# A change to a kernel

A Trainium2 kernel in raw Bass. Each change is traced through the code before it is run; then its result is given, and at the end why.

## The inputs

From the reference program:

~~~python
D_MODEL = 1024
BATCH = 1
SEQ = 256
DEPTH = 2
N_A_LAYERS = DEPTH // 2
N_B_LAYERS = DEPTH - N_A_LAYERS
EXPAND = 2
D_A = EXPAND * D_MODEL
POOL_WINDOWS = (2, 4, 8, 16)
N_POOL_GROUPS = len(POOL_WINDOWS)
POOL_GW = D_A // N_POOL_GROUPS
ATTN_PAIRS = ((128, 1), (512, 4), (2048, 16))
N_GROUPS = len(ATTN_PAIRS)
N_HEADS = 16
HEAD_DIM = D_MODEL // N_HEADS
D_B = N_HEADS * HEAD_DIM
BLK = 128
DN_ALPHA = (2 * DEPTH) ** 0.25
DN_BETA = (8 * DEPTH) ** -0.25
LN_EPS = 1e-5
NEG_INF = -1e30
GRID_W = 64
CTX_LEN = 256
HEAD_DIM_2 = 64
ROPE_THETA = 10000.0
ROPE_FREQS = HEAD_DIM_2 // 4
Q_BLOCK = 128
A_HEADS = 8
A_KV_HEADS = 2
B_HEADS = 4
B_V_DIM = 2 * HEAD_DIM_2
C_HEADS = 8
C_KV_HEADS = 2
C_WINDOW = 128
D_HEADS = 8
NA_ROWS = 8
NA_COLS = 16
EVEN_SPLITS = (A_HEADS * HEAD_DIM_2, A_KV_HEADS * HEAD_DIM_2, A_KV_HEADS * HEAD_DIM_2,
               2 * B_HEADS * HEAD_DIM_2, 2 * B_HEADS * HEAD_DIM_2, B_HEADS * B_V_DIM)
IN_WIDTH = sum(EVEN_SPLITS)
EPS = 1e-6
def setup_inputs(seed=0):
    out = dict(first_inputs(seed))
    for name, value in second_inputs(seed + 1).items():
        if name != "x":
            out[name + "_2"] = value
    return out
def setup_inputs(seed=0):
    import zlib
    import numpy as np
    out = dict(_drawn_inputs(seed))
    spreads = {}
    factors = {'scale_a': 3.795,
     'qk_norm_a_2': 8.0,
     'diff_subln_2': 6.116,
     'sink_c_2': 8.0,
     'rpb_d_2': 8.0}
    for name, (base, spread) in spreads.items():
        noise = np.random.default_rng([zlib.crc32(name.encode()), seed]).standard_normal(out[name].shape)
        drawn = base * np.exp(spread * noise) if base else spread * noise
        out[name] = __import__('jax').numpy.asarray(drawn.astype(out[name].dtype))
    for name, factor in factors.items():
        out[name] = (out[name] * factor).astype(out[name].dtype)
    return out
~~~

## The kernel

This version passes the check below. Parts that the changes do not touch are left out, as marked.

~~~python
from contextlib import ExitStack
import concourse.bass as bass
import numpy as np
from concourse import mybir
F32 = mybir.dt.float32
F32R = mybir.dt.float32r
I32 = mybir.dt.int32
ALU = mybir.AluOpType
ACT = mybir.ActivationFunctionType
AX_X = mybir.AxisListType.X
P = 128
D = 1024
# ... lines 13 to 15 left out
NW = 512
# ... lines 17 to 38 left out
ITEMS_KEPT = 8
# ... lines 40 to 42 left out
MODS = {
    ('k', 0, 0): [(0, 0), (0, 1)],
    ('side', 0): [(0, 2), (0, 3)],
    ('side', 1): [(0, 4), (0, 5)],
    ('side', 2): [(0, 6), (0, 7)],
    ('side', 3): [(0, 8), (0, 9), (0, 10), (0, 11)],
# ... lines 49 to 55 stand in the diff
def side_steps():
    placed = []
    for qr in range(4):
        mods = [("mod",) + m for m in MODS["side", qr]]
        if qr < 3:
# ... lines 61 to 68 left out
def plan_units():
# ... lines 70 to 84 left out
        src, idx, first = {"k": ("w_kv", (), 0), "q": ("w_in_b", (0,), 0), "v": ("w_kv", (), NG)}[what]
        units.append(Unit((what, qr, g), 8, QW, [(src, idx, 0, (first + g) * D + qr * QW)]))
    for what in "kqv":
# ... lines 88 to 91 left out
    for _, step in side_steps():
        if step[0] == "mod":
# ... lines 94 to 98 left out
    for l in range(2):
        std(("q2", l, 0), "w_in_2", (l,), 0, 0)
        units.append(Unit(("k2", l, 0), 8, 256, [("w_in_2", (l,), 0, 512)]))
        std(("q2", l, 1), "w_in_2", (l,), 0, 768)
        std(("k2", l, 1), "w_in_2", (l,), 0, 1280)
        std(("v2", l, 1), "w_in_2", (l,), 0, 1792)
        for n in range(2):
            std(("out2", l, n), "w_out_2", (l,), 0, n * NW)
        for j in range(9):
            if j < 8:
                std(("in", l, j), "w_mlp_in_2", (l,), 0, j * NW)
            if j:
                units.append(Unit(("out", l, j - 1), 4, NW,
# ... lines 112 to 118 stand in the diff
            for layer, j in MODS.get(("turn",) + u.name[1:], []):
                std(("mod", layer, j), "w_mod_2", (layer,), 0, j * NW)
    w = 0
# ... lines 122 to 130 left out
LOW_ON_GPSIMD = [("mod",) + m for name, ms in MODS.items() for m in ms
                 if name not in (("q2", 1, 0), ("side", 0), ("side", 1), ("side", 2))]
def low_on_gpsimd(w):
    name = SPLIT[w].name
    return name in LOW_ON_GPSIMD or (name[0] != "mod" and w > 1 and w % 2 == 0)
def constants():
# ... lines 137 to 151 left out
    inv = (np.float32(10000.0) ** (-np.arange(16, dtype=np.float32) / np.float32(16))).astype(np.float32)
    ang = pos[..., None] * inv
# ... lines 154 to 166 left out
def plan_stage():
    slot, before = {}, {}
    for l in range(2):
        for part in range(2 - l):
            tiles = [("q", l, part, t) for t in range(4 if l == 0 else 2)] + [("k", l, part, t) for t in range(4)]
            for n, key in enumerate(tiles):
                slot[key] = n % 3
                before[key] = (tiles[n - 3][0] + "turn",) + tiles[n - 3][1:] if n >= 3 else None
    return slot, before
STAGE, STAGE_BEFORE = plan_stage()
class Counts:
# ... lines 178 to 180 left out
    def did(self, sem, *labels):
        n = self.now[sem] = self.now.get(sem, 0) + 1
        for label in labels:
            assert label not in self.marks, label
            self.marks[label] = (sem, n)
        return self.sems[sem], 1
# ... lines 187 to 191 left out
    def after(self, *label):
        if self.known is None:
            return self.sems["tensor"], 1
        sem, n = self.known.marks[label]
        return self.sems[sem], n
# ... lines 197 to 202 left out
def build(nc, T, out, counts):
    did, after = counts.did, counts.after
    with ExitStack() as ctx:
# ... lines 206 to 239 left out
        hss = tile(ctx, "hss", [P, 3, 8])
        hrs = tile(ctx, "hrs", [P, 3, 8])
        nmax = tile(ctx, "nmax", [P, ITEMS_KEPT, 2])
        rsum = tile(ctx, "rsum", [P, ITEMS_KEPT, 2])
        rinv = tile(ctx, "rinv", [P, ITEMS_KEPT, 2])
        esink = tile(ctx, "esink", [P, ITEMS_KEPT])
        lam = tile(ctx, "lam", [P, 4])
# ... lines 247 to 268 left out
        mix = tile(ctx, "mix", [P, 4, D])
# ... lines 270 to 280 left out
        subtmp = tile(att, "subtmp", [P, NW])
# ... lines 282 to 374 left out
        def _(pe):
            mm = nc.tensor.matmul
            last = {}
            turn = [0, 0]
            state = {"banks": list(range(8))}
            def job(*label, side=0):
# ... lines 381 to 383 left out
                if b in last:
                    pe.wait_ge(*after("read", *last[b]))
# ... lines 386 to 437 left out
            def mod(l, j, side=0):
                u = UNIT[("mod", l, j)]
                o = job("mod", l, j, side=side)
                if l == 0 and j == 0:
                    pe.wait_ge(*after("cond"))
                for k in range(KD):
                    wait_weights(u, k)
                    mm(o[0:4, :], condp[:, k, :], whalf(whi, u, k, 0, NW), start=k == 0, stop=False)
                    ins = mm(o[0:4, :], condp[:, k, :], whalf(wlo, u, k, 0, NW), start=False, stop=k == KD - 1)
                ins.then_inc(*did("tensor", ("mod", l, j), ("used", u.n)))
# ... lines 448 to 457 left out
            def mods_before(name):
                for m in MODS.get(name, []):
                    mod(*m)
# ... lines 461 to 540 left out
                            by_feature(UNIT[step[:3]], step[:3], 0, S if step[0] == "q2" else 2 * S, tiles=[step[3]], side=1)
# ... lines 542 to 608 left out
            mods_before(("k", 0, 0))
            turn_features("f1", lambda t: hx[:, t, :], 2, [("ln", 0, 0), ("ln", 0, 1)])
            for what in "kq":
                for g in range(NG):
                    by_feature(UNIT[what, 0, g], (what, 0, g), 0, S, feat=("f1", 2) if (what, g) == ("k", 0) else None,
                               tiles=range(2))
# ... lines 615 to 623 left out
            for l in range(2):
                nt = 4 if l == 0 else 2
                mods_before(("q2", l, 0))
                mod_columns(l, 0)
                turn_features(("n1", l), lambda t: mix[:, t, :], 4, [("xn", l, 0, t) for t in range(4)])
                def turn_heads(what, part, tiles, ntile):
                    for t in tiles:
                        r = STAGE[(what, l, part, t)]
                        o = job(what + "turn", l, part, t)
                        pe.wait_ge(*after("staged", what, l, part, t))
                        off = 256 if what == "k" and part == 0 else 0
                        for j in range(ntile):
                            ins = nc.tensor.transpose(o[:, j * P:(j + 1) * P], EE[l][:, r, off + j * P:off + j * P + P], ident[:, :])
                        ins.then_inc(*did("tensor", (what + "turn", l, part, t)))
# ... lines 638 to 647 stand in the diff
                    if l == 0 and part == 0:
                        mod_columns(0, 1)
                        gate_rows(0)
                    beside = l == 1
                    if beside:
                        mod_columns(1, 1)
                        gate_rows(1)
                    if beside:
# ... lines 656 to 661 stand in the diff
                mods_before(("in", l, 0))
                turn_features(("n2", l), lambda t: mix[:, t, :], nt, [("xn", l, 1, t) for t in range(nt)])
                if l == 1:
# ... lines 665 to 721 left out
        def _(act):
            copy = nc.scalar.activation
# ... lines 724 to 729 left out
            def split_to(name, ahead=1):
                split_hi(act, last_split(name, ahead), st)
            def split_mods(name, i):
                if i < len(MODS.get(name, [])):
                    split_to(("mod",) + MODS[name][i])
            def src(*label):
                return ps[:, counts.bank(*label), :]
            def split_features(name, nt, tmp=None):
                per = 4 // nt
                for j in range(KD // per):
# ... lines 740 to 746 left out
                    copy(dst, got.rearrange("p (a b) -> p a b", a=per), ACT.Copy).then_inc(
                        *did("scalar", ("fhi", name, j)))
            def save_mod(l, j):
                act.wait_ge(*after("read", "mod", l, j))
                q = j % 4 * 32
                act.dma_start(modd[l, :, j * NW:(j + 1) * NW], modrow[q:q + 4, :]).then_inc(
                    loads[f"modsave{j % 4}"], 16)
            act.wait_ge(loads["cond"], 16)
            copy(cond[:, :, :], cond[:, :, :], ACT.Silu).then_inc(*did("scalar", ("silu",)))
            act.wait_ge(*after("silu"))
            copy(condp[:, :, 0:2], cond[:, :, :], ACT.Copy).then_inc(*did("scalar", ("cond high",)))
# ... lines 758 to 760 left out
            for g in range(4):
                split_to(("gate", g))
                for e in range(4):
                    act.wait_ge(*after("gate", g, e))
                    copy(sgate[:, g * 4 + e, :], src("gate", g, e)[:, 0:S], ACT.Silu).then_inc(
                        *did("scalar", ("sgate", g * 4 + e), ("read", "gate", g, e)))
            def u_copy(g):
                split_to(("u", g))
                for t in range(XT):
# ... lines 770 to 772 left out
                    copy(utok[:, t, :], src("u", g, t), ACT.Copy).then_inc(
                        *did("scalar", ("utok", g, t), ("read", "u", g, t)))
            def pooled_hi(g):
                for c in range(0, 4, 2):
                    act.wait_ge(*after("pooled", g, c))
                    copy(phi[:, c:c + 2, :], src("pooled", g, c).rearrange("p (a b) -> p a b", a=2), ACT.Copy).then_inc(
                        *did("scalar", ("phi", g, c)))
            def y_hi(g):
                for e in range(4):
                    act.wait_ge(*after("ymul", g * 4 + e))
                    copy(yhi[:, g * 4 + e, :], sgate[:, g * 4 + e, :], ACT.Copy).then_inc(
# ... lines 784 to 802 left out
            def root(out_, in_, n, e, *label):
                copy(out_, in_, ACT.Sqrt, scale=1.0 / n, bias=eps[:, e:e + 1]).then_inc(*did("scalar", label))
            for t in range(XT):
                split_mods(("k", 0, 0), t)
                act.wait_ge(*after("var", 0, t))
                root(rstd[:, t:t + 1], mv[:, t, 1:2], 1, 1, "root", "ln", 0, t)
            for m in MODS[("k", 0, 0)]:
                save_mod(*m)
            split_features("f1", 2, (-1, 0))
            def exps(i, it):
# ... lines 813 to 816 left out
                if kind in "AB":
                    if i >= 3:
                        act.wait_ge(*after("t", items[i - 3], 0))
                    for j, n in parts:
                        labels = [("read", "s", it, j)]
# ... lines 822 to 825 left out
                        copy(e[:, i % 3, j * 512:j * 512 + n], src("s", it, j)[:, 0:n], ACT.Exp,
                             bias=nmax[:, i % ITEMS_KEPT, j:j + 1], accum_out=rsum[:, i % ITEMS_KEPT, j:j + 1]).then_inc(*did("scalar", *labels))
                    return
                n = kt * P
                if kind == "C":
                    copy(esink[:, i % ITEMS_KEPT:i % ITEMS_KEPT + 1], sinkr[:, h:h + 1], ACT.Exp, bias=nmax[:, i % ITEMS_KEPT, 0:1]).then_inc(
                        *did("scalar", ("esink", it)))
                copy(e[:, i % 3, 0:n], e[:, i % 3, 0:n], ACT.Exp, bias=nmax[:, i % ITEMS_KEPT, 0:1],
                     accum_out=rsum[:, i % ITEMS_KEPT, 0:1]).then_inc(*did("scalar", ("exp", it), ("probs", it)))
            def prob_copy(i, it):
                _, kt, _ = item_info(it)
                p = p1 if it[0] == "first" else PP[it[1]]
                for b in range(0, kt, 4):
# ... lines 839 to 842 left out
                    copy(p[:, i % 2, b * P:b * P + n], src("t", it, b)[:, 0:n], ACT.Copy).then_inc(
                        *did("scalar", ("pT", it, b), ("read", "t", it, b)))
            def projected_last(what, n):
                act.wait_ge(*after(what, 1, 1, n))
                dst = {"q2": qT_b[:, n, S:2 * S], "k2": kT_b[:, 2 + n, :], "v2": vv_b[:, n, P:P + NW]}[what]
                labels = [("vv", 1, 1, n)] if what == "v2" else [(what[0] + "T", 1, 1, t) for t in range(4)] if n == 3 else []
                copy(dst, src(what, 1, 1, n)[:, 0:S if what == "q2" else NW], ACT.Copy,
                     scale=QSCALE if what == "q2" else 1.0).then_inc(*did("scalar", ("read", what, 1, 1, n), *labels))
            def projected(what, qr, g, n):
                if what in ("q2", "k2", "v2"):
                    projected_last(what, n)
                    return
                act.wait_ge(*after(what, qr, g, n))
                dst = {"k": kT1[:, qr % 2, g * 2 + n, :], "q": qT1[:, qr % 2, g * 2 + n, :], "v": v1[:, qr % 2, n, g, :]}[what]
                copy(dst, src(what, qr, g, n)[:, 0:QW], ACT.Copy, scale=QSCALE if what == "q" else 1.0).then_inc(
                    *did("scalar", (what + "1", qr, g, n), ("read", what, qr, g, n)))
            def attend(items, mods, steps=()):
                for i in range(len(items) + 3):
                    if i < len(items):
                        exps(i, items[i])
                    for m in mods_at(i, items, mods):
                        split_to(("mod",) + m)
                    for at, step in steps:
                        if at == i and first_of_unit(step):
                            split_to(first_of_unit(step))
                        if at == i and step[0] != "mod":
                            projected(*step)
                    if 0 <= i - 2 < len(items):
                        prob_copy(i - 2, items[i - 2])
                    for m in mods_at(i - 2, items, mods):
                        save_mod(*m)
                    for at, step in steps:
                        if at == i - 1 and step[0] == "mod":
                            save_mod(*step[1:])
# ... lines 877 to 898 left out
            for n in range(2):
                split_to(("gb", n))
                for t in range(XT):
                    act.wait_ge(*after("gb", n, t))
                    copy(gb[:, t, n * NW:(n + 1) * NW], src("gb", n, t), ACT.Silu).then_inc(
                        *did("scalar", ("gbs", n, t), ("read", "gb", n, t)))
# ... lines 905 to 914 left out
            def squares(label, t):
                copy(mix[:, t, :], H(t), ACT.Square, accum_out=sumsq[:, t:t + 1]).then_inc(*did("scalar", label))
            def half_square(l, which, t, n):
                if (t, n) != (0, 0):
                    act.wait_ge(counts.sems["scalar"], counts.now["scalar"])
                if which == 0:
                    act.wait_ge(*after("out2", l, n, t))
                    got = src("out2", l, n, t)
                elif l == 0:
                    act.wait_ge(*after("summed", t, n))
                    got = mix[:, t, n * NW:(n + 1) * NW]
# ... lines 926 to 928 left out
                copy(htmp[:, n, :], got, ACT.Square, accum_out=sumh[:, t, n:n + 1]).then_inc(
# ... lines 930 to 934 left out
            def stream_root(l, which, group):
                if which or l:
                    act.wait_ge(*after("resid", *((l, 0) if which else (0, 1)), group))
                for t in group:
                    squares(("sq", l, which, t), t)
                act.wait_ge(counts.sems["scalar"], counts.now["scalar"])
                t, n = group[0], len(group)
                root(rstd[:, t:t + n], sumsq[:, t:t + n], D, 0, "stream root", l, which, group)
            split_mods(("q2", 0, 0), 0)
            for t in range(XT):
                act.wait_ge(*after("var", 1, t))
                root(rstd[:, t:t + 1], mv[:, t, 1:2], 1, 1, "root", "ln", 1, t)
            def values_copy(l):
                split_to(("v2", l, 1))
                for t in range(4):
                    act.wait_ge(*after("v2", l, 1, t))
                    copy(VV[l][:, t, :], src("v2", l, 1, t), ACT.Copy).then_inc(
                        *did("scalar", ("vv", l, 1, t), ("read", "v2", l, 1, t)))
            for l in range(2):
                nt = 4 if l == 0 else 2
                groups = GROUPS[l]
                if l == 0:
                    for i, group in enumerate(STREAM_GROUPS):
# ... lines 958 to 963 left out
                        split_mods(("q2", 0, 0), i + 1)
# ... lines 965 to 970 left out
                for m in MODS[("q2", l, 0)]:
                    save_mod(*m)
# ... lines 973 to 977 left out
                if l == 0:
                    act.wait_ge(*after("lam sums"))
                    copy(lam[:, 0:2], lam[:, 0:2], ACT.Exp).then_inc(*did("scalar", ("lam exp",)))
                else:
                    act.wait_ge(*after(("n1", 1), 7))
                    act.dma_start(colmask, T["t_cols"]).then_inc(loads["bias"], 16)
                    for h0 in (0, 4):
                        for r in range(4):
# ... lines 986 to 988 left out
                            b = (hc[:, r // 2, :] if h0 else mix[:, XT + r // 2, :])[r % 2 * GRID:(r % 2 + 1) * GRID, :]
                            act.dma_start(b.rearrange("p (a b) -> p a b", b=GRID), rows).then_inc(loads["bias"], 16)
                for part in range(2 - l):
                    sets = (("q", range(nt)), ("k", range(4)))
                    for what, tiles in sets:
# ... lines 994 to 996 left out
                        for t in tiles:
                            key = (what, l, part, t)
                            a = src(what + "2", l, part, t)
# ... lines 1000 to 1005 stand in the diff
                            if normed:
                                copy(EE[l][:, STAGE[key], 512:512 + w], a[:, 0:w], ACT.Square).then_inc(
                                    *did("scalar", ("squared",) + key))
                            elif t >= XT and not small:
                                copy(EE[l][:, STAGE[key], 0:w], a[:, 0:w], ACT.Copy).then_inc(
                                    *did("scalar", ("staged",) + key, ("read", what + "2", l, part, t)))
                    split_mods(("turn", l, part), 0)
                    for what, tiles in sets:
                        n = 2 if what == "k" and part == 0 else 4
                        dst = (QT if what == "q" else KT)[l]
                        for t in tiles:
                            act.wait_ge(*after(what + "turn", l, part, t))
                            copy(dst[:, 0:n, t * P:t * P + P],
                                 src(what + "turn", l, part, t)[:, 0:n * P].rearrange("p (a b) -> p a b", a=n),
                                 ACT.Copy, scale=QSCALE if what == "q" else 1.0).then_inc(
                                *did("scalar", (what + "T", l, part, t), ("read", what + "turn", l, part, t)))
                    for m in MODS.get(("turn", l, part), []):
                        save_mod(*m)
                    if l == 0 and part == 0:
                        save_gates(0)
                    if l == 0 and part == 1:
                        values_copy(l)
                    items = items_second(l, part)
                    if l == 1:
# ... lines 1030 to 1035 stand in the diff
                split_features(("fo", l), nt)
                for n in range(2):
                    split_to(("out2", l, n))
# ... lines 1039 to 1041 left out
                for i in range(4):
# ... lines 1043 to 1049 left out
                    if i != 1 and i != 2:
                        split_mods(("in", l, 0), i and 1)
                for m in MODS.get(("in", l, 0), []):
                    save_mod(*m)
# ... lines 1054 to 1057 left out
                for j in range(9):
                    if j < 8:
                        split_to(("in", l, j))
                        for e in range(4):
# ... lines 1062 to 1065 left out
                            copy(htmp[:, e % 2, 0:nt * P], src("in", l, j, e)[:, 0:nt * P], ACT.Relu).then_inc(
                                *did("scalar", ("relu", l, j, e), ("read", "in", l, j, e)))
# ... lines 1068 to 1070 left out
                            copy(hhi[:, j % 2, e, 0:nt * P], htmp[:, e % 2, 0:nt * P], ACT.Copy).then_inc(
# ... lines 1072 to 1076 left out
                for i in range(4):
# ... lines 1078 to 1084 left out
                    if l == 0 and i >= 2:
                        split_mods(("q2", 1, 0), i - 2)
# ... lines 1087 to 1093 left out
        def _(dve):
            v = nc.vector
            st = [0]
            def split_to(name, ahead=1):
                split_lo(dve, v, last_split(name, ahead), st, False)
            def link(ins, *labels):
                ins.then_inc(*did("vector", *labels))
                dve.wait_ge(counts.sems["vector"], counts.now["vector"])
            def split_mods(name, i):
                if i < len(MODS.get(name, [])):
                    split_to(("mod",) + MODS[name][i])
            def src(*label):
                return ps[:, counts.bank(*label), :]
# ... lines 1107 to 1114 left out
            def modulate(name, nt, l, which, A=None, B=None):
                per = 4 // nt
                for j in range(KD // per):
# ... lines 1118 to 1126 left out
                    ins.then_inc(*did("vector", ("modulated", name, j), ("read", name, j)))
# ... lines 1128 to 1188 left out
            def layer_norm(i, name):
                for t in range(XT):
                    for n in range(2):
                        dve.wait_ge(*after("read", name, n, t))
# ... lines 1193 to 1195 left out
                before = ("q2", 0, 0) if i else ("k", 0, 0)
                split_mods(before, 0)
                for t in range(XT):
                    if i == 0:
                        split_mods(before, t + 1)
# ... lines 1201 to 1205 left out
            def mod_row(l, j):
                dve.wait_ge(*after("mod", l, j))
                if l or j > 3:
                    dve.wait_ge(loads[f"modsave{j % 4}"], 16 * (3 * l + j // 4))
                q = j % 4 * 32
                v.tensor_copy(modrow[q:q + 4, :], src("mod", l, j)[0:4, :]).then_inc(*did("vector", ("read", "mod", l, j)))
# ... lines 1212 to 1217 left out
            split_mods(("k", 0, 0), 1)
            for m in MODS[("k", 0, 0)]:
                mod_row(*m)
            dve.wait_ge(loads["lncol"], 16)
            modulate("f1", 2, -1, 0, lncol[:, 0, :], lncol[:, 1, :])
            def maxima(i, it):
# ... lines 1224 to 1226 left out
                if kind in "AB":
                    for j, n in parts:
                        ins = v.reduce_max(nmax[:, i % ITEMS_KEPT, j:j + 1], src("s", it, j)[:, 0:n], AX_X, negate=True)
# ... lines 1230 to 1235 left out
                if kind == "first":
                    n = parts[0][1]
                    for g in range(NG):
# ... lines 1239 to 1241 left out
                        if (t and g >= 1) or g == 2:
                            labels.append(("read", "s", it, bank))
# ... lines 1244 to 1248 left out
                else:
# ... lines 1250 to 1254 left out
                    link(v.tensor_copy(e[:, S:2 * S], a[:, S:2 * S]), ("read", "s", it, 0))
                ins = v.reduce_max(nmax[:, i % ITEMS_KEPT, 0:1], e[:, 0:kt * P], AX_X, negate=True)
                if kind == "C":
                    link(ins)
                    ins = v.tensor_tensor(nmax[:, i % ITEMS_KEPT, 0:1], nmax[:, i % ITEMS_KEPT, 0:1], nsink[:, h:h + 1], ALU.min)
                ins.then_inc(*did("vector", ("max", it)))
            def combine(i, it):
                _, kt, _ = item_info(it)
                n = kt * P
                e = EE[0][:, i % 3, :]
                dve.wait_ge(*after("exp", it))
                link(v.reciprocal(rinv[:, i % ITEMS_KEPT, :], rsum[:, i % ITEMS_KEPT, :]))
                link(v.tensor_scalar(rinv[:, i % ITEMS_KEPT, 1:2], rinv[:, i % ITEMS_KEPT, 1:2], lam[:, 3:4], None, ALU.mult))
                link(v.tensor_scalar(e[:, 512:512 + n], e[:, 512:512 + n], rinv[:, i % ITEMS_KEPT, 1:2], None, ALU.mult))
                v.scalar_tensor_tensor(out=e[:, 0:n], in0=e[:, 0:n], scalar=rinv[:, i % ITEMS_KEPT, 0:1], in1=e[:, 512:512 + n],
                                       op0=ALU.mult, op1=ALU.add).then_inc(*did("vector", ("probs", it)))
            def outputs(i, it):
                kind, l, h, t = it
                dve.wait_ge(*after("o", it))
                if kind != "B":
                    dve.wait_ge(*after("exp", it))
                    if kind == "C":
                        link(v.tensor_tensor(rsum[:, i % ITEMS_KEPT, 0:1], rsum[:, i % ITEMS_KEPT, 0:1], esink[:, i % ITEMS_KEPT:i % ITEMS_KEPT + 1], ALU.add))
                    link(v.reciprocal(rinv[:, i % ITEMS_KEPT, 0:1], rsum[:, i % ITEMS_KEPT, 0:1]))
                if kind == "first":
                    g = gb[:, t, (l * 4 + h) * DH:(l * 4 + h + 1) * DH]
                    dve.wait_ge(*after("gbs", l // 2, t))
                    v.scalar_tensor_tensor(out=g, in0=src("o", it)[:, 0:DH], scalar=rinv[:, i % ITEMS_KEPT, 0:1], in1=g,
                                           op0=ALU.mult, op1=ALU.mult).then_inc(*did("vector", ("gated", it), ("read", "o", it)))
                elif kind == "B":
                    link(v.tensor_copy(mix[:, t, NW + h * P:NW + (h + 1) * P], src("o", it)[:, 0:P]), ("read", "o", it))
                    if h == 3:
                        pair_norm(t)
                else:
                    at = (NW if kind == "D" else 0) + h * DH
                    v.tensor_scalar(mix[:, t, at:at + DH], src("o", it)[:, 0:DH], rinv[:, i % ITEMS_KEPT, 0:1], None, ALU.mult).then_inc(
                        *did("vector", ("read", "o", it), *([("mixed out", 1, t)] if kind == "D" and h == 7 else [])))
            def pair_norm(t):
                m = mix[:, t, NW:2 * NW].rearrange("p (h d) -> p h d", d=P)
                e = subtmp[:, :].rearrange("p (h d) -> p h d", d=P)
                link(v.tensor_tensor(e, m, m, ALU.mult))
                link(v.reduce_sum(hss[:, 0, 0:4], e, AX_X))
                rsqrt(hrs[:, 0, 0:4], hss[:, 0, 0:4], P, EPS)
                link(v.tensor_tensor(m, m, heads_view(hrs[:, 0, 0:4], (1, 4), (0, P)), ALU.mult))
                link(v.tensor_tensor(m, m, heads_view(sublng[:, :], (0, 4), (1, P)), ALU.mult), ("mixed out", 0, t))
            def attend(items, mods, steps=()):
                for i in range(len(items) + 4):
                    if i < len(items):
                        maxima(i, items[i])
                    for at, step in steps:
                        if at == i and first_of_unit(step):
                            split_to(first_of_unit(step))
                        if at == i and step[0] == "mod":
                            mod_row(*step[1:])
                    for m in mods_at(i - 1, items, mods):
                        split_to(("mod",) + m)
                        mod_row(*m)
                    if items[0][0] == "B" and 0 <= i - 1 < len(items):
                        combine(i - 1, items[i - 1])
                    if 0 <= i - 4 < len(items):
                        outputs(i - 4, items[i - 4])
            def mod_columns(l, r):
                n = 16 * (r + 1)
                dve.wait_ge(*after("modT", l, r))
                dve.wait_ge(loads["modb"], 16)
                dve.wait_ge(loads["normc"], 16)
                parts = src("modT", l, r)[:, 0:4 * n].rearrange("p (x a b) -> p x a b", x=2, a=2)
                link(v.tensor_tensor(modT[:, :, 0:n], parts[:, 0], heads_view(modb[:, l, 16 * r:], (0, 2), (1, n)), ALU.add))
                link(v.tensor_tensor(modT[:, :, 0:n], parts[:, 1], modT[:, :, 0:n], ALU.add), ("read", "modT", l, r))
# ... lines 1324 to 1333 left out
            def gate_rows(l):
# ... lines 1335 to 1337 left out
                v.tensor_copy(grow[:, :], src("grow", l)[0:32, 0:P]).then_inc(*did("vector", ("growc", l), ("read", "grow", l)))
# ... lines 1339 to 1357 left out
            def normed(l, which, group):
# ... lines 1359 to 1363 left out
                for t in group:
                    v.tensor_scalar(mix[:, t, :], H(t), rstd[:, t:t + 1], None, ALU.mult).then_inc(
                        *did("vector", ("xn", l, which, t)))
            def gated_half(l, which, t, n):
# ... lines 1368 to 1371 left out
                key = ("out2", l, n, t) if which == 0 else ("acc", t, n)
                v.tensor_tensor(mix[:, t, n * NW:(n + 1) * NW], src(*key), gates[:, vec, n * NW:(n + 1) * NW], ALU.mult).then_inc(
                    *did("vector", ("read",) + key, ("gated half", l, which, t, n)))
# ... lines 1375 to 1392 left out
            def stage(what, l, part, t):
# ... lines 1394 to 1413 left out
                read = ("read", what + "2", l, part, t)
                heads = lambda ap: ap.rearrange("p (h d) -> p h d", d=DH)
                if t < XT:
# ... lines 1417 to 1426 left out
                    link(ins, read)
                    if norm:
                        link(v.tensor_tensor(e[:, 0:w], e[:, 0:w], e[:, 512:512 + w], ALU.add))
                elif norm:
                    link(v.tensor_tensor(heads(e[:, 0:w]), heads(a[:, 0:w]), heads_view(qkg[:, i, :], (0, nh), (1, DH)), ALU.mult), read)
                if small:
# ... lines 1433 to 1438 left out
                    else:
                        v.tensor_copy(dst, dup(a[:, 0:w])).then_inc(*did("vector", ("staged",) + key, read))
# ... lines 1441 to 1446 left out
            for l in range(2):
                nt = 4 if l == 0 else 2
                groups = GROUPS[l]
                if l == 0:
                    for group in STREAM_GROUPS:
                        normed(0, 0, group)
                    split_mods(("q2", 0, 0), 1)
                mod_columns(l, 0)
                for m in MODS[("q2", l, 0)]:
                    mod_row(*m)
                if l == 0:
                    dve.wait_ge(loads["ropes"], 64)
                    for i in range(2):
                        v.tensor_tensor_reduce(lamrow[:, 2 * i, :], lamrow[:, 2 * i, :], lamrow[:, 2 * i + 1, :], 1.0, 0.0,
                                               ALU.mult, ALU.add, lam[:, i:i + 1]).then_inc(
                            *did("vector", *([("lam sums",)] if i else [])))
                modulate(("n1", l), 4, l, 0)
                if l == 0:
                    dve.wait_ge(*after("lam exp"))
                    link(v.tensor_tensor(lam[:, 2:3], lam[:, 1:2], lam[:, 0:1], ALU.subtract))
                    link(v.tensor_scalar(lam[:, 3:4], lam[:, 2:3], -LAM0, None, ALU.add))
# ... lines 1468 to 1478 left out
                for part in range(2 - l):
                    for what, tiles in (("q", range(nt)), ("k", range(4))):
                        split_to((what + "2", l, part))
                        for t in tiles:
                            stage(what, l, part, t)
                    for m in MODS.get(("turn", l, part), []):
                        split_to(("mod",) + m)
                        mod_row(*m)
# ... lines 1487 to 1491 left out
                    if l == 1:
                        mod_columns(1, 1)
# ... lines 1494 to 1499 stand in the diff
                    if n == 0:
                        for t in range(nt):
                            gated_half(l, 0, t, 0)
                for i in range(4):
# ... lines 1504 to 1506 left out
                            gated_half(l, 0, t, 1)
                    if 0 <= i - 1 < 2:
# ... lines 1509 to 1516 stand in the diff
                for j in range(9):
                    if j < 8:
# ... lines 1519 to 1523 left out
                    if j:
                        split_to(("out", l, j - 1))
                        if l == 0:
                            for n in range(2):
                                for t in range(nt):
                                    m = mix[:, t, n * NW:(n + 1) * NW]
                                    key = ("acc", j - 1, t, n)
                                    dve.wait_ge(*after(*key))
                                    if j > 1:
                                        dve.wait_ge(*after("read", "acc", j - 2, t, n))
# ... lines 1534 to 1536 left out
                                    ins.then_inc(*did("vector", ("read",) + key, *([("summed", t, n)] if j == 8 else [])))
# ... lines 1538 to 1540 left out
                for i in range(4):
# ... lines 1542 to 1550 left out
                    if l == 0 and i >= 2:
                        split_mods(("q2", 1, 0), i - 2)
        @block.gpsimd
        def _(pool):
            p = nc.gpsimd
            st = [0]
            def split_to(name, ahead=1):
                split_lo(pool, p, last_split(name, ahead), st, True)
# ... lines 1559 to 1566 left out
            def gain_shift(t, *label):
                h = hx[:, t, :]
                p.tensor_tensor(h, h, lnrow[:, 0, :], ALU.mult).then_inc(*did("pool"))
                pool.wait_ge(counts.sems["pool"], counts.now["pool"])
# ... lines 1571 to 1580 stand in the diff
            gain_shift(1, "ln", 1, 1)
            for l in range(2):
                nt = 4 if l == 0 else 2
                split_to(("q2", l, 0), 0)
                low_modulated(("n1", l), 4, l, 0)
                if l == 1:
                    split_to(("q2", 1, 1))
                    pool.wait_ge(loads["bias"], 16 * 9)
                    for n, b in enumerate((mix[:, XT:2 * XT, :], hc[:, :, :])):
# ... lines 1590 to 1604 left out
                if l == 0:
                    pool.wait_ge(loads["g01"], 32)
                    for t, n in [(t, 0) for t in range(4)] + [(t, 1) for t in range(4)]:
                        pool.wait_ge(*after("sqh", 0, 1, t, n))
                        m = mix[:, t, n * NW:(n + 1) * NW]
# ... lines 1610 to 1654 left out
~~~

## The check

Each version is built for the chip and then run in the instruction-level simulator with its race detector on. The run must end, and the outputs must be finite and agree with the reference within bounds. A version can fail by a data race, a semaphore race, a deadlock, NaN or inf, wrong values, a read of memory that it has not written, or a refusal by the build. The simulator fills memory that was never written with NaN and refuses most reads of bytes that still belong to an earlier tile. The race detector takes semaphore waits and drains, with what follows from them, as order. Queue order serves between TensorE's matmuls and transposes, except in the row-tile case below; on another engine it does not order a compute instruction's write after an earlier compute instruction's read, whatever the distance. It also counts as data races, when nothing orders them, two engines on one PSUM bank and 32-partition quadrant, reads included; two matmuls from different row tiles of one tiling mode into one bank and quadrant; and two Pool instructions in which different Q7 cores both read or both write the same 16 partitions, the cores being counted from each operand's start partition. A wait on an engine's compute instruction covers its earlier compute instructions. Most reads of SBUF or PSUM bytes last written under another tensor's name are refused, padding included.

## Change 1, to the kernel above

~~~diff
--- before.py
+++ after.py
@@ -49,7 +49,8 @@
     ('q2', 0, 0): [(1, 0), (1, 1)],
     ('turn', 0, 0): [(1, 2)],
     ('q2', 0, 1): [(1, 3), (1, 4), (1, 5)],
-    ('out2', 0, 0): [(1, 6), (1, 7), (1, 8)],
+    ('out2', 0, 0): [(1, 6), (1, 7)],
+    ('fo', 0): [(1, 8)],
     ('in', 0, 0): [(1, 9)],
     ('q2', 1, 0): [(1, 10), (1, 11)],
 }
@@ -112,7 +113,7 @@
                                   [("w_mlp_out_2", (l,), (j - 1) * NW, n * NW) for n in range(2)]))
     weights, units = units, []
     for u in weights:
-        for layer, j in MODS.get(u.name, []):
+        for layer, j in MODS.get(u.name, []) + (MODS["fo", 0] if u.name == ("out2", 0, 0) else []):
             std(("mod", layer, j), "w_mod_2", (layer,), 0, j * NW)
         units.append(u)
         if u.name[0] == "k2":
@@ -638,10 +639,13 @@
                 for part in range(2 - l):
                     by_token(UNIT[("q2", l, part)], ("q2", l, part), range(nt), feat=None if part else (("n1", l), 4))
                     by_token(UNIT[("k2", l, part)], ("k2", l, part), range(4), width=256 if part == 0 else NW)
-                    turn_heads("q", part, range(nt), 4)
                     if part == 1:
                         by_token(UNIT[("v2", l, 1)], ("v2", l, 1), range(2), last=False)
-                    mods_before(("turn", l, part))
+                    for m in MODS.get(("turn", l, part), [])[:-1]:
+                        mod(*m)
+                    turn_heads("q", part, range(nt), 4)
+                    for m in MODS.get(("turn", l, part), [])[-1:]:
+                        mod(*m)
                     turn_heads("k", part, range(4), 2 if part == 0 else 4)
                     if part == 1:
                         by_token(UNIT[("v2", l, 1)], ("v2", l, 1), range(2, 4))
@@ -656,6 +660,7 @@
                         state["banks"] = list(range(6))
                     attend(items_second(l, part), mods_second(l, part), side_steps_last() if beside else ())
                     state["banks"] = list(range(8))
+                mods_before(("fo", l))
                 turn_features(("fo", l), lambda t: mix[:, t, :], nt, [("mixed out", l, t) for t in range(nt)])
                 for n in range(2):
                     by_token(UNIT[("out2", l, n)], ("out2", l, n), range(nt), feat=None if n else (("fo", l), nt))
@@ -1000,6 +1005,8 @@
                             act.wait_ge(*after(what + "2", l, part, t))
                             if small:
                                 copy(VV[l][:, t, 0:P], a[:, P:2 * P], ACT.Copy).then_inc(*did("scalar", ("vv", l, part, t)))
+                            if part == 1 and what == "q" and t == 3:
+                                split_to(("k2", l, part))
                             normed = l == 0 and part == 0
                             if (normed or (t >= XT and not small)) and STAGE_BEFORE[key]:
                                 act.wait_ge(*after(*STAGE_BEFORE[key]))
@@ -1030,6 +1037,9 @@
                         act.wait_ge(loads["odd"], 48)
                         save_gates(1)
                     attend(items, mods_second(l, part), side_steps_last() if l else ())
+                for m in MODS.get(("fo", l), []):
+                    split_to(("mod",) + m)
+                    save_mod(*m)
                 for t in range(nt):
                     act.wait_ge(*after("mixed out", l, t))
                 load_gates(l, 0)
@@ -1494,6 +1504,9 @@
                         gate_rows(1)
                     items = items_second(l, part)
                     attend(items, mods_second(l, part), side_steps_last() if l else ())
+                for m in MODS.get(("fo", l), []):
+                    split_to(("mod",) + m)
+                    mod_row(*m)
                 low_features(("fo", l), nt)
                 for n in range(2):
                     split_to(("out2", l, n))
@@ -1509,8 +1522,8 @@
                         residual(l, 0, groups[i - 1])
                     if 0 <= i - 2 < 2:
                         normed(l, 1, groups[i - 2])
-                    if i == 3:
-                        split_mods(("in", l, 0), 1)
+                    if i == 3 and l == 0:
+                        split_to(("mod",) + MODS["in", 0, 0][-1])
                 for m in MODS.get(("in", l, 0), []):
                     mod_row(*m)
                 modulate(("n2", l), nt, l, 1)
@@ -1571,10 +1584,12 @@
                 p.tensor_tensor(h, h, lnrow[:, 1, :], ALU.add).then_inc(*did("pool", label))
             split_to(("k", 0, 0), 0)
             low_modulated("f1", 2, -1, 0)
+            split_to(("k", 0, 0))
             pool.wait_ge(*after("f1", 3))
             pool.wait_ge(loads["lna"], 32)
             for t in range(XT):
                 gain_shift(t, "h1", t)
+                split_to(("k", 0, 2))
             split_to(("outb", 1))
             pool.wait_ge(loads["lnb"], 32)
             pool.wait_ge(*after("centred", 1))
~~~

### Trace

1. The hunks in order.
- `MODS`: mod (1,8) moves from `('out2', 0, 0)` to a new key `('fo', 0)`.
- Weight plan: the units before out2(0,0) stay (1,6), (1,7), (1,8).
- PE, second projections: `turn_heads("q", ...)` moves behind v2 tiles 0 and 1. The turn mods are cut into `[:-1]` and `[-1:]`. PSUM banks are touched.
- PE: `mods_before(("fo", l))` comes before `turn_features(("fo", l), ...)`.
- ACT: `split_to(("k2", l, part))` at part 1, q, t = 3 touches the high weights.
- ACT: split and save of the fo mod after attend touch `modsave0`.
- DVE: the same place gets a split and `mod_row`.
- DVE: at i == 3 and l == 0, a split to the last mod of `("in", 0, 0)`.
- Pool: `split_to(("k", 0, 0))`, and `split_to(("k", 0, 2))` inside the XT loop.

2. Does the weight order still match its use? For u = ("out2", 0, 0) the expression gives [(1,6), (1,7)] + [(1,8)]. PE takes (1,8) after the attend and before out2. `mods_second` is not printed, but the unit order agrees if it reads the out2 list. `LOW_ON_GPSIMD` runs over all names in `MODS`; ("fo", 0) is not among the four exclusions, so (1,8) stays on Pool as it was. For l = 1, `MODS.get(("fo", 1), [])` is empty on ACT and DVE, and `mods_before` uses the same get on PE. The names agree.

3. Does the modrow reuse count hold for (1,8)? `mod_row` waits for `loads["modsave0"]` at 16 * (3 * 1 + 8 // 4) = 80. Saves with j % 4 == 0 before it are (0,0), (0,4), (0,8), (1,0), (1,4): five, so 80. ACT then waits `after("read", "mod", 1, 8)` and DVE waits `after("mod", 1, 8)`. PE needs the ACT and DVE or Pool splits, which precede those waits on each engine. There is no cycle, and the full count is waited for, as the Trainium skill's DMA page on increments of 16 requires.

4. Turn mods. `("turn", 0, 0)` holds one mod, so `[:-1]` is empty and `[-1:]` gives (1,2), emitted between the q and k turns as before. Part 1 and l = 1 have none. Part 0 is therefore unchanged, and only part 1 of l = 0 has new PE order.

5. Part 1, l = 0, PE job order now:
- q2 t0..3
- k2 t0..3
- v2 t0, t1
- qturn t0..3
- kturn t0..3
- v2 t2, t3

Number the jobs from v2 t0 = n. Then v2 t1 = n+1, qturn = n+2..n+5, kturn t0 = n+6, t1 = n+7, t2 = n+8, t3 = n+9. Previously qturn was n..n+3, v2 was n+4 and n+5, and kturn was n+6..n+9.

6. Can v2 t0 start before the q turns? It reuses the bank of the job eight earlier, q2 t0, which DVE's `stage` reads (t < XT) without needing any turn, since `STAGE_BEFORE` is None for n < 3. v2 t1 reuses q2 t1's bank, likewise. Its high weights: ACT stops at q t3, whose staging slot is 3 % 3 = 0, on `act.wait_ge(*after(*STAGE_BEFORE[key]))`, that is qturn t0. The added `split_to(("k2", l, part))` stands before that wait, and with `ahead=1` it appears to reach v2. This is the purpose of that hunk. DVE's split to k2 comes before its first k stage, which waits for qturn t1. So the start of v2 closes, as far as the omitted split bodies allow.

7. Which banks do the k turns take? `state["banks"]` is `list(range(8))` here and `turn` is a counter per side, so side 0 rotates over eight banks; the picking line itself (381 to 383) is left out. kturn t2 = n+8 falls on the bank of v2 t0, and kturn t3 = n+9 on that of v2 t1. `job` has `if b in last: pe.wait_ge(*after("read", *last[b]))`, so PE must meet ("read", "v2", 0, 1, 0) before it transposes k tile 2.

8. Who gives that read? Only `values_copy`: `copy(VV[l][:, t, :], src("v2", l, 1, t), ACT.Copy)` with `("read", "v2", l, 1, t)`. ACT reaches it under `if l == 0 and part == 1: values_copy(l)`, which stands after the loop over `sets` that runs `act.wait_ge(*after(what + "turn", l, part, t))` for q 0..3 and then k 0..3. By hand: ACT copies qturn 0..3, kturn 0 and kturn 1, then waits for kturn t2. PE waits in the job of kturn t2 for ACT's copy of v2 t0. ACT's queue is strict FIFO, so the copy cannot pass the wait.

9. Could something else break it? `projected_last` also copies v2, but for l = 1. The engine that frees v2's bank for l = 0 is ACT alone. In the old order v2 t0 was n+4, whose bank returned at n+12, after v2 t3 at n+11; kturn t2 reused qturn t0's bank, freed by ACT's earlier q copies. The old order thus kept exactly clear of this, which supports the rotation of eight.

10. The remaining places. `MODS["in", 0, 0][-1]` is (1,9); the DVE split at i == 3 precedes its `mod_row`. The Pool split names ("k", 0, 0) and ("k", 0, 2) are real units, and a second call in the loop should find its target already reached. The waits on used slots are in lines left out. PE's k projections follow f1, not the h1 gains, so no printed line turns these splits into a cycle.

11. Weighing: the mod move and the early splits look sound on the printed lines. The moved q turns close a cycle on two PSUM banks between PE and ACT: PE holds k tile 2 until v2 tile 0 is read, and ACT reads v2 only after k tile 3 has been turned. With an eight-bank rotation this happens on every schedule. No race or wrong value is met before it. The forecast is a deadlock in layer 0, part 1. The remaining doubt lies in the unseen line that picks the bank.

Verdict before the run: it deadlocks (chance of passing: 6 in 100).

### Result

The version deadlocked.

~~~text
DeadlockException: Deadlock detected!
simulate(): machine quiescent with 31 timeline(s) still parked — deadlock:
  core 0 I-11358: parked on SemWait { wait: SyncWait { sync_type: semaphore, id: 100, ant_name: Some("tensor"), wait_mode: sem_ge_imm, wait_value: Some(416), wait_reg: None }, receive_overhead_ns: 8 }
  core 0 I-13995: parked on SemWait { wait: SyncWait { sync_type: semaphore, id: 100, ant_name: Some("tensor"), wait_mode: sem_ge_imm, wait_value: Some(420), wait_reg: None }, receive_overhead_ns: 7 }
[cut]
~~~

## Trying a fix

Steps 7 and 8 hold. Value 416 is likely ACT's wait for k turn 2; 420 likely DVE's for the first score, after k turns 2 and 3 and v2 tiles 2 and 3. ACT must read v2 tiles 0 and 1 before its k-turn waits.

~~~diff
--- before.py
+++ after.py
@@ -950,7 +950,6 @@
                 act.wait_ge(*after("var", 1, t))
                 root(rstd[:, t:t + 1], mv[:, t, 1:2], 1, 1, "root", "ln", 1, t)
-            def values_copy(l):
-                split_to(("v2", l, 1))
-                for t in range(4):
+            def values_copy(l, tiles):
+                for t in tiles:
                     act.wait_ge(*after("v2", l, 1, t))
                     copy(VV[l][:, t, :], src("v2", l, 1, t), ACT.Copy).then_inc(
@@ -1021,4 +1020,6 @@
                         n = 2 if what == "k" and part == 0 else 4
                         dst = (QT if what == "q" else KT)[l]
+                        if (l, part, what) == (0, 1, "k"):
+                            values_copy(l, range(2))
                         for t in tiles:
                             act.wait_ge(*after(what + "turn", l, part, t))
@@ -1032,5 +1033,6 @@
                         save_gates(0)
                     if l == 0 and part == 1:
-                        values_copy(l)
+                        split_to(("v2", l, 1))
+                        values_copy(l, range(2, 4))
                     items = items_second(l, part)
                     if l == 1:
~~~

PE finishes v2 tiles 0 and 1 before the q turns, so ACT's early copies need no later PE job, and they free both banks before k turns 2 and 3. Overwriting VV[0] stays ordered behind the part 0 attention by the tensor wait. The weight split keeps its old place. Each label is still made once. The remaining risk is a fault hidden behind this one, most likely around mod (1,8), whose Pool split is not printed. Chance of passing: 83 in 100.

The patched version passed the check.

The pass confirms that the early copies break the cycle on both banks; the patched version was not run on a chip. The patch cures the fault and keeps the whole change. "ACT must read v2 tiles 0 and 1 before its k-turn waits" is too strict: tile 0 may be read just before the wait for k turn 2, and tile 1 before that for k turn 3. ACT's k-turn copies now queue behind two v2 copies. The Pool doubt rested on left-out lines.

## Why change 1 failed

The deciding rule is in the code: `job` lets PE reuse a bank only after `("read", ...)` of its last content, so the engine that gives the read has to reach it before any wait on the job that reuses the bank. Before the change v2 t0 was the fifth of these jobs, and its bank came back only after all k turns. A chip would hang too, since the waits are real semaphores and the Trainium skill's PSUM page gives ScalarE a strict FIFO queue.

The trace in hindsight. Steps 7 and 8 decided it. Recounted, the n+8 and n+9 of step 7 hold, and so does the 80 of step 3. Step 7 rested on the left-out line that picks the bank, and step 6 on the omitted split bodies; step 2 assumed what `mods_second` reads, and step 3 a Pool split that is not printed. Both runs fit the eight-bank rotation, though the message prints no label. The deadlock came before the moved mod and before any comparison of the outputs, so it left the mod and the values behind the early Pool splits open. The patched version keeps them and passed, so they did no harm there, although no run tested them alone.

To carry over. When PE jobs that share a rotating set of PSUM banks are reordered, renumber them and find for each reused bank the instruction that reads its old content. Then check that the reading engine reaches that read before any wait on the job that reuses the bank, or on a later one, be it direct or through another engine.
